# A change to a kernel

A Trainium2 kernel in raw Bass. Each change is traced through the code before it is run; then its result is given, and at the end why.

## The inputs

From the reference program:

~~~python
D_MODEL = 1024
BATCH = 1
SEQ = 256
DEPTH = 1
CHUNK = 64
D_MIX = 2 * D_MODEL
SSD_WIDTH = D_MIX // 2
SSD_HEAD_DIM = 64
SSD_HEADS = SSD_WIDTH // SSD_HEAD_DIM
SSD_GROUPS = 2
SSD_HPG = SSD_HEADS // SSD_GROUPS
SSD_STATE = 128
SSD_CONV = 4
SSD_CONV_CH = SSD_WIDTH + 2 * SSD_GROUPS * SSD_STATE
SC_WIDTH = D_MIX - SSD_WIDTH
SC_GROUP_DIM = 64
SC_GROUPS = SC_WIDTH // SC_GROUP_DIM
SC_CONV = 3
IN_COLS = SSD_WIDTH + SSD_CONV_CH + SSD_HEADS + 3 * SC_WIDTH
N_EXPERT_GROUPS = 4
EXPERTS_PER_GROUP = 8
N_EXPERTS = N_EXPERT_GROUPS * EXPERTS_PER_GROUP
TOP_K_IN_GROUP = 2
D_FF_EXPERT = D_MODEL // 2
EXPERT_BLOCK = 128
EPS = 1e-6
D_MIX_2 = D_MODEL
D_LRU = D_MIX_2 // 2
LRU_BLOCKS = 8
LRU_BLOCK = D_LRU // LRU_BLOCKS
CONV_WIDTH = 4
LRU_C = 8.0
GLA_HEADS = 4
GLA_DV = (D_MIX_2 - D_LRU) // GLA_HEADS
GLA_DK = GLA_DV // 2
GLA_K = GLA_HEADS * GLA_DK
GLA_V = GLA_HEADS * GLA_DV
GATE_RANK = 16
GATE_TAU = 16.0
D_FF = ((8 * D_MODEL // 3 + 255) // 256) * 256
def setup_inputs(seed=0):
    out = dict(first_inputs(seed))
    for name, value in second_inputs(seed + 1).items():
        if name != "x":
            out[name + "_2"] = value
    return out
def setup_inputs(seed=0):
    import zlib
    import numpy as np
    out = dict(_drawn_inputs(seed))
    spreads = {}
    factors = {'norm1_2': 2.931,
     'lru_ba_2': 42.729,
     'lru_bi_2': 33.63,
     'gla_b_alpha_2': 8.0,
     'gla_norm_2': 6.733,
     'norm2_2': 4.272,
     'final_norm_2': 7.755,
     'conv_b_2': 4.27}
    for name, (base, spread) in spreads.items():
        noise = np.random.default_rng([zlib.crc32(name.encode()), seed]).standard_normal(out[name].shape)
        drawn = base * np.exp(spread * noise) if base else spread * noise
        out[name] = __import__('jax').numpy.asarray(drawn.astype(out[name].dtype))
    for name, factor in factors.items():
        out[name] = (out[name] * factor).astype(out[name].dtype)
    return out
~~~

## The kernel

This version passes the check below. Parts that the changes do not touch are left out, as marked.

~~~python
from contextlib import ExitStack
import numpy as np
import concourse.bass as bass
from concourse import mybir
F32 = mybir.dt.float32
F32R = mybir.dt.float32r
I32 = mybir.dt.int32
ALU = mybir.AluOpType
ACT = mybir.ActivationFunctionType
AX_X = mybir.AxisListType.X
P = 128
T = 256
TB = T // P
D = 1024
KC = D // P
EPS = 1e-6
# ... lines 17 to 19 left out
XC = XBC // P
# ... lines 21 to 23 left out
NG, EPG, NE, FF = 4, 8, 32, 512
CAP = 32
ROUND = NE * CAP
# ... lines 27 to 34 left out
SLOTS = 6
# ... lines 36 to 47 left out
def bcast(ap, shape):
    return ap.broadcast_to(shape)
# ... lines 50 to 52 left out
def build(nc, ctx, x, w, out, stop=9):
    def sb(name, shape, dt=F32, where=ctx):
        return where.enter_context(nc.sbuf_tensor(name, shape, dt))
    def sem(name):
        return ctx.enter_context(nc.semaphore(name))
# ... lines 58 to 64 left out
    res = sb("res", [P, TB, D])
    ident = sb("ident", [P, P])
    m_le = sb("m_le", [P, P])
    m_gt = sb("m_gt", [P, P])
    ones = sb("ones", [P, P])
    blk64 = sb("blk64", [P, P])
    iota_f = sb("iota_f", [P, P])
    iota_p = sb("iota_p", [P, 1])
# ... lines 73 to 78 left out
    w_rt = sb("w_rt", [P, KC, NG + NE])
    w_al = sb("w_al", [RANK + 1, 256])
    sm = sb("sm", [P, 96])
    rounds_i = sb("rounds_i", [1, 2], I32)
    sp4 = sb("sp4", [P, 8, LC])
    bank = [ctx.enter_context(nc.psum_tensor(f"bank{i}", [P, 512], F32)) for i in range(8)]
    ph = ExitStack()
# ... lines 86 to 96 left out
    adt = sb("adt", [P, 8, TB, HEADS], where=ph)
    ef = sb("ef", [P, 2, HEADS], where=ph)
# ... lines 99 to 126 stand in the diff
    k_tok = sb("k_tok", [P, TB, 256], where=ph)
    v_tok = sb("v_tok", [P, TB, 512], where=ph)
# ... lines 129 to 134 left out
    gnorm = sb("gnorm", [P, P], where=ph)
# ... lines 136 to 142 left out
    def cols_unit(wt, *spans):
        u = len(units)
        parts, at = [], 0
        for c0, n in spans:
            dst = whole(u).rearrange("p (k n) -> p k n", k=KC)[:, :, at:at + n]
# ... lines 148 to 153 left out
        dst = whole(u)[:, 0:n * D].rearrange("p (k n) -> p k n", k=n)
        src = wt[chunk * P:(chunk + n) * P, :].rearrange("(k p) n -> p k n", p=P)
# ... lines 156 to 184 left out
    UA, GA = len(units), len(grans)
# ... lines 186 to 196 left out
    G_FF = len(grans)
# ... lines 198 to 213 left out
    GEND = len(grans)
    assert (UA, GA) == (15, 60) and sorted(GO) == list(range(FC)), sorted(GO)
    ld_x = sem("ld_x")
    ld_par = sem("ld_par")
    landed = [sem(f"landed{s}") for s in range(SLOTS)]
# ... lines 219 to 224 stand in the diff
    act_chain = sem("act_chain")
    pool_chain = sem("pool_chain")
    par_turned = sem("par_turned")
    par_ready = sem("par_ready")
    ss_act = sem("ss_act")
    ms_ready = sem("ms_ready")
    rstd_ready = sem("rstd_ready")
    nrm_dve = sem("nrm_dve")
    nrm_act = sem("nrm_act")
# ... lines 234 to 281 left out
    res_mix = sem("res_mix")
    stored = sem("stored")
    ld_fgain = sem("ld_fgain")
    lt_ready = sem("lt_ready")
    tok_turned = sem("tok_turned")
    tok_act = sem("tok_act")
    tok_dve = sem("tok_dve")
# ... lines 289 to 296 stand in the diff
    xt_kept = sem("xt_kept")
    gu_raw = sem("gu_raw")
# ... lines 299 to 306 left out
    moe_added = sem("moe_added")
    res_moe = sem("res_moe")
    res_mid = sem("res_mid")
    lam_ready = sem("lam_ready")
    c_const = sem("c_const")
    c_mask = sem("c_mask")
    ld_c = sem("ld_c")
# ... lines 314 to 350 left out
    res_mix2 = sem("res_mix2")
# ... lines 352 to 355 left out
    res_ffn = sem("res_ffn")
# ... lines 357 to 360 left out
    neg_half = sm[:, 8:24]
    N_ROWS_A = sum(tile == 0 for _, tile, _, _ in PROWS)
    N_SMALL = len(PROWS) + 3 + 2 + 1 + NG + 2
    def counter(semaphore):
        n = [0]
        def link(eng, ins):
            n[0] += 1
            ins.then_inc(semaphore, 1)
# ... lines 369 to 376 stand in the diff
        link_dve(dve, nc.vector.tensor_tensor_reduce(
            out=dst[:, 1, :], in0=src[:, 1, :], in1=src[:, 1, :], scale=1.0, scalar=0.0,
            op0=ALU.mult, op1=ALU.add, accum_out=sm[:, 1:2]))
        dve.wait_ge(ss_act, n + 1)
        nc.vector.tensor_scalar(sm[:, 2:4], sm[:, 0:2], 1.0 / D, EPS, ALU.mult, ALU.add).then_inc(ms_ready, 1)
        dve.wait_ge(rstd_ready, n + 1)
        nc.vector.tensor_scalar(dst[:, 0, :], src[:, 0, :], sm[:, 4:5], None, ALU.mult).then_inc(nrm_dve, 1)
    def norm_pool(pool, n):
        pool.wait_ge(ms_ready, n + 1)
        nc.gpsimd.tensor_tensor(sm[:, 4:6], sm[:, 2:4], neg_half[:, 0:2], ALU.pow).then_inc(rstd_ready, 1)
    def turn_pe(pe, n, t, src):
        pe.wait_ge(nrm_act, n + 1)
        pe.wait_ge(nrm_dve, n + 1)
        for c in range(KC):
            if t == 0 and TURN_BANK[c] == 4:
                pe.wait_ge(par_ready, 1)
            for b in range(TB):
                mm = nc.tensor.transpose(bank[TURN_BANK[c]][:, b * P:(b + 1) * P], src[:, b, c * P:(c + 1) * P], ident[:, :])
            mm.then_inc(turned, 1)
# ... lines 396 to 438 left out
    def turn_gran(pe, g, dst, a, t=None):
# ... lines 440 to 448 left out
    def flow_gran(pe, g, dsts, a, k0):
# ... lines 450 to 458 left out
        mm.then_inc(gran_used, 1)
# ... lines 460 to 465 left out
    def row_gran(pe, g, banks, a_chunk, first, last, free=None):
        pe.wait_ge(split_lo, g + 1)
        pe.wait_ge(split_hi, g + 1)
        for b in range(TB):
            for half in range(2):
                if free is not None:
                    pe.wait_ge(free[0], free[1] + 2 * b + half)
                for i, (wt, x_part) in enumerate(PASSES):
# ... lines 474 to 486 stand in the diff
        link_pool(pool, nc.gpsimd.tensor_tensor(u2, u, u, ALU.mult))
# ... lines 488 to 512 left out
        for name, tile, row, n in PROWS:
# ... lines 514 to 532 left out
    def _(sp):
        sp.dma_start(res[:, :, :], x.rearrange("(b p) d -> p b d", p=P)).then_inc(ld_x, 16)
        sp.wait_ge(ld_par, 16 * N_ROWS_A)
        for u in range(UA):
# ... lines 537 to 541 left out
            if u < 2:
                sp.wait_ge(*unit_landed(u))
            if u == 1:
                load_small(sp)
        if stop == 1:
            sp.wait_ge(res_mix, 1)
            sp.dma_start(out.rearrange("(b p) d -> p b d", p=P), res[:, :, :]).then_inc(stored, 16)
            sp.wait_ge(stored, 16)
            return
        def load_expert(x, e, of_pair, free):
            s = E_SLOT[of_pair]
            for n, name in enumerate(("w_gate", "w_up", "w_down")):
                if free is not None and n != 1:
                    sp.wait_ge(gu_raw if n == 0 else ye_raw, free)
# ... lines 556 to 558 left out
        for i in range(2):
            for s in range(3):
                u = max(u for u in range(UA) if u % SLOTS == E_SLOT[i] + s)
# ... lines 562 to 567 stand in the diff
        sp.wait_ge(routed, 1)
        n_rounds = sp.value_load(rounds_i[0:1, 0:1], min_val=1, max_val=T // CAP)
        with sp.If(n_rounds > 1):
# ... lines 571 to 574 left out
        if stop in (2, 3):
            sp.wait_ge(res_moe if stop == 2 else res_mid, 1)
            sp.dma_start(out.rearrange("(b p) d -> p b d", p=P), res[:, :, :]).then_inc(stored, 16)
            sp.wait_ge(stored, 16)
            return
        before_last = sp.value_load(rounds_i[0:1, 1:2], min_val=NE - 1, max_val=NE * T // CAP - 1)
        for u in range(UA, len(units)):
            s = u % SLOTS
            if u < UA + SLOTS:
                sp.wait_ge(ye_raw if s % 3 == 2 else gu_raw, before_last if s >= 3 else before_last + 1)
            else:
                sp.wait_ge(split_hi, last_gran[u - SLOTS] + 1)
# ... lines 587 to 592 stand in the diff
            sp.wait_ge(stored, 16)
            return
        for b in range(TB):
            sp.wait_ge(out_ready, b + 1)
            sp.dma_start(out[b * P:(b + 1) * P, :], nrm[:, b, :]).then_inc(stored, 16)
        sp.wait_ge(stored, 16 * TB)
    @block.gpsimd
    def _(pool):
        def mask(tile, op, step, mult, base=0):
# ... lines 602 to 694 left out
        log1p_pool(pool, sp4[:, 2, :], sp4[:, 3, :], sp4[:, 4, :], sp4[:, 5, :], sp4[:, 6, :])
# ... lines 696 to 721 stand in the diff
        act.wait_ge(ld_x, 16)
        norm_act(act, 0, res, xdt)
        act.wait_ge(par_turned, 1)
        nc.scalar.activation(par[:, 0:ROWS_A], bank[4][:, 0:ROWS_A], ACT.Copy).then_inc(par_ready, 1)
        act.wait_ge(par_ready, 1)
        turn_act(act, 0, "norm_mix")
        def copy_xbc(i):
            act.wait_ge(gran_used, i + 1)
# ... lines 730 to 734 left out
            nc.scalar.activation(cv[:, i % 3, :], bank[i % 4][:, 0:T], ACT.Copy,
                                 scale=pcol("ssd_conv_w", 3 * XC + i)).then_inc(xbc_copied, 1)
        def silu_xbc(i):
            act.wait_ge(conv_done, i + 1)
            dst = cv[:, i % 3, :] if i < KC else bc_t[:, i - KC, :]
            nc.scalar.activation(dst, cv[:, i % 3, :], ACT.Silu, bias=pcol("ssd_conv_b", i)).then_inc(silu_done, 1)
        def keep_x(i):
            act.wait_ge(x_turned, i + 1)
            src = bank[4 + i % 2][:, 0:T].rearrange("p (b c) -> p b c", b=TB)
# ... lines 744 to 837 left out
                    hi_ssd(n + 2 * (g == G_WO + 3))
# ... lines 839 to 846 stand in the diff
                                 scale=pcol("norm_ffn", c)).then_inc(tok_act, 1)
        act.wait_ge(margin, 1)
        nc.scalar.activation(r8[:, 5, :, 0:NG], r8[:, 4, :, 0:NG], ACT.Exp).then_inc(exp_ready, 1)
        act.wait_ge(margin, 2)
        nc.scalar.activation(r1[:, 5, :], r1[:, 4, :], ACT.Exp).then_inc(exp_ready, 1)
        act.wait_ge(routed, 1)
        n_rounds = act.value_load(rounds_i[0:1, 0:1], min_val=1, max_val=T // CAP)
        def expert_act(x, e):
# ... lines 855 to 857 left out
            nc.scalar.activation(h_t[:, :], bank[4][:, 0:P], ACT.Copy).then_inc(ht_kept, 1)
            act.wait_ge(ye_raw, x + 1)
            for j in range(2):
                ins = nc.scalar.activation(y_e[CAP * e:CAP * (e + 1), 256 * j:256 * (j + 1)],
                                           bank[2][CAP * j:CAP * (j + 1), 0:256], ACT.Copy)
            ins.then_inc(ye_act, 1)
        with act.Fori(0, n_rounds) as r:
# ... lines 865 to 882 stand in the diff
        turn_act(act, 1, "norm1_2")
# ... lines 884 to 890 left out
        for g in range(GA + 2, G_FF):
            hi(act, g)
            if g == GA + 2:
                act.wait_ge(c_mask, 1)
                act.wait_ge(z_raw, 1)
                nc.scalar.activation(z_t[0:RANK, :], bank[7][0:RANK, 0:T], ACT.Copy).then_inc(zt_kept, 1)
            if GA + 2 <= g < GA + 6:
                c = g - GA - 2
                act.wait_ge(gran_used, GA + c + 1)
                nc.scalar.activation(lpad[:, c, 3:T + 3], bank[c][:, 0:T], ACT.Copy).then_inc(lx_copied, 1)
# ... lines 901 to 945 left out
            if G_LG + 2 <= g < G_LG + 6:
                c = g - G_LG - 2
                act.wait_ge(gran_used, G_LG + c + 1)
                nc.scalar.activation(lgate[:, c, :], bank[c][:, 0:T], ACT.Gelu_apprx_tanh).then_inc(lgate_kept, 1)
            if g == G_LG + 3:
                act.wait_ge(o_raw, 1)
                act.wait_ge(upd_raw, 1)
                for n in range(2):
                    nc.scalar.activation(v_tok[:, n, :], bank[4 + n][:, :], ACT.Square).then_inc(o_sq, 1)
            if G_LG + 4 <= g < G_LG + 8:
                c = g - G_LG - 4
                act.wait_ge(lru_prod, c + 1)
                nc.scalar.activation(act_q[:, 0, c, :], nrm[:, 1, c * T:(c + 1) * T], ACT.Copy).then_inc(lru_hi, 1)
            if g == G_WO2 + 4:
                for b in range(TB):
                    act.wait_ge(gla_turned, b + 1)
                    nc.scalar.activation(act_q[:, 0, 4:8, b * P:(b + 1) * P],
                                         bank[6 + b][:, :].rearrange("p (c t) -> p c t", c=4), ACT.Copy)\
# ... lines 964 to 975 stand in the diff
            hi(act, g)
            for f in range(FC):
                if g == GU[f] + 2:
                    act.wait_ge(gran_used, GU[f] + 1)
# ... lines 980 to 982 left out
                if g == GU[f] + 3:
                    act.wait_ge(f_prod, f + 1)
                    if f >= 8:
# ... lines 986 to 992 stand in the diff
        dve.wait_ge(const_ready, 1)
        link_dve(dve, nc.vector.memset(sm[:, 24:25], EPS))
        norm_dve(dve, 0, res, xdt)
# ... lines 996 to 1010 left out
        def conv_xbc(i):
            dve.wait_ge(xbc_copied, i + 1)
            for tap in range(3):
                ins = nc.vector.scalar_tensor_tensor(out=cv[:, i % 3, :], in0=pad[:, i % 3, tap:tap + T],
# ... lines 1015 to 1104 left out
        for g in range(GA):
# ... lines 1106 to 1136 left out
            for h in range(2):
                for n in range(2 * h, 2 * h + 2):
                    if g == (G_SC + 21, G_WO)[h]:
                        norm_y(n)
                    if g == (G_SC + 22, G_WO + 1)[h]:
# ... lines 1142 to 1152 stand in the diff
            nc.vector.tensor_scalar(tok_t[:, c, :], bank[c % 4][:, 0:T], pcol("norm_ffn", c), None,
                                    ALU.mult).then_inc(tok_dve, 1)
        def by_token(v, n):
            return bcast(v.unsqueeze(2), [P, TB, n])
        def first_max(v, top, n, eq, at, best, hot):
            link_dve(dve, nc.vector.tensor_reduce(top, v, AX_X, ALU.max))
            link_dve(dve, nc.vector.tensor_tensor(eq, v, by_token(top, n), ALU.is_equal))
            link_dve(dve, nc.vector.scalar_tensor_tensor(
                out=at, in0=eq, scalar=-100.0, in1=bcast(iota_f[:, 0:n].unsqueeze(1), [P, TB, n]),
                op0=ALU.mult, op1=ALU.add))
# ... lines 1163 to 1172 stand in the diff
        def by_group(v):
            return v.rearrange("p b (g e) -> p b g e", g=NG)
        def over_experts(v):
# ... lines 1176 to 1182 stand in the diff
        first_max(r8[:, 6, :, :], r1[:, 2, :], EPG, r8[:, 2, :, :], r8[:, 3, :, :], r1[:, 7, :], r8[:, 7, :, :])
        link_dve(dve, nc.vector.scalar_tensor_tensor(out=r8[:, 8, :, :], in0=r8[:, 7, :, :], scalar=-3e38,
                                                     in1=r8[:, 6, :, :], op0=ALU.mult, op1=ALU.add))
        first_max(r8[:, 8, :, :], r1[:, 3, :], EPG, r8[:, 2, :, :], r8[:, 3, :, :], r1[:, 7, :], r8[:, 9, :, :])
        nc.vector.tensor_tensor(r1[:, 4, :], r1[:, 3, :], r1[:, 2, :], ALU.subtract).then_inc(margin, 1)
# ... lines 1188 to 1190 left out
        nc.vector.tensor_tensor(rt[:, 4, :, :], rt[:, 2, :, :], rt[:, 3, :, :], ALU.add).then_inc(member, 1)
# ... lines 1192 to 1194 left out
        link_dve(dve, nc.vector.tensor_scalar(r1[:, 6, :], r1[:, 5, :], 1.0, None, ALU.add))
        link_dve(dve, nc.vector.tensor_tensor(r1[:, 6, :], r1[:, 6, :], r1[:, 1, :], ALU.mult))
# ... lines 1197 to 1253 stand in the diff
                for s in range(2):
                    k = 8 * r + 2 * i + s
                    for half in range(2):
                        dve.wait_ge(xt_raw, 2 * k + half + 1)
                        nc.vector.tensor_tensor(
                            x_t[:, s, 4 * half:4 * half + 4, :],
# ... lines 1260 to 1266 stand in the diff
                        dve.wait_ge(gate_silu, x + 1)
                        nc.vector.tensor_tensor(h_e[:, :], h_e[:, :], bank[0][:, P:2 * P], ALU.mult)\
                          .then_inc(h_ready, 1)
                        dve.wait_ge(ye_raw, x + 1)
                        for j in range(2, 4):
                            ins = nc.vector.tensor_copy(y_e[CAP * e:CAP * (e + 1), 256 * j:256 * (j + 1)],
                                                        bank[2][CAP * j:CAP * (j + 1), 0:256])
# ... lines 1274 to 1298 stand in the diff
        for g in range(GA, GA + 2):
            lo(dve, g)
# ... lines 1301 to 1304 left out
        def conv_lru(c):
            dve.wait_ge(lx_copied, c + 1)
            dve.wait_ge(c_mask, 1)
            for tap in range(4):
                wc = pcol("conv_w_2", tap * LC + c)
                src = lpad[:, c, tap:tap + T]
# ... lines 1311 to 1314 left out
                ins = nc.vector.scalar_tensor_tensor(out=lx[:, c, :], in0=src, scalar=wc, in1=lx[:, c, :],
# ... lines 1316 to 1319 left out
        for g in range(GA + 2, G_FF):
# ... lines 1321 to 1379 left out
            if g == G_LG + 4:
# ... lines 1381 to 1387 left out
                for n in range(2):
                    v = v_tok[:, n, :].rearrange("p (c d) -> p c d", c=4)
                    gv = g_tok[:, :, :].rearrange("p b (c q d) -> p q (b c) d", c=2, q=2)[:, n]
                    ins = nc.vector.tensor_tensor(v, v, gv, ALU.mult)
                ins.then_inc(gla_ready, 1)
# ... lines 1393 to 1401 left out
            if g == G_WO2 + 4:
                for b in range(TB):
                    dve.wait_ge(gla_hi, b + 1)
                    nc.vector.tensor_tensor(act_q[:, 1, 4:8, b * P:(b + 1) * P],
# ... lines 1406 to 1415 stand in the diff
            lo(dve, g)
        turn_dve(dve, 2, "norm2_2")
        for g in range(G_FF + 2, GEND):
            lo(dve, g)
            for f in range(FC):
# ... lines 1421 to 1423 left out
                                            ALU.mult).then_inc(f_prod, 1)
                if g == GU[f] + 3:
# ... lines 1426 to 1438 stand in the diff
        pe.wait_ge(ld_par, 16 * N_ROWS_A)
# ... lines 1440 to 1564 left out
        for g in range(G_WO, GA):
# ... lines 1566 to 1576 left out
            row_gran(pe, g, bank[0:4], a, g == G_WO, g == GA - 1, (b_used, 5) if g == G_WO else None)
            if g < G_WO + 3:
# ... lines 1579 to 1602 stand in the diff
        nc.tensor.matmul(bank[5][:, 0:NE], m_lt[:, :], rt[:, 4, 0, :], start=True, stop=True)
        for o, last in ((NE, m_lt), (2 * NE, ones)):
# ... lines 1605 to 1621 stand in the diff
                                o = (4 * half + c) * P
                                mm = nc.tensor.matmul(bank[5 + half][:, c * P:(c + 1) * P], tok[:, b, o:o + P],
# ... lines 1624 to 1629 stand in the diff
                        turn = 16 * r + 4 * i + 2 * s + e // 2 + 1
# ... lines 1631 to 1641 left out
                        nc.tensor.transpose(bank[4][:, 0:P], h_e[:, :], ident[:, :]).then_inc(ht_raw, 1)
# ... lines 1643 to 1653 left out
                                                      start=(c == 0), stop=(c == FF // P - 1))
# ... lines 1655 to 1660 stand in the diff
                        nc.tensor.matmul(bank[M_BANK[q]][:, :], gmat[:, s, b * P:(b + 1) * P],
                                         y_e[:, half * 512:(half + 1) * 512], start=True, stop=True)\
# ... lines 1663 to 1670 stand in the diff
        def lru_gates(c):
            pe.wait_ge(lx_ready, c + 1)
            if c == 0:
                pe.wait_ge(ld_c, 16 * 5)
# ... lines 1675 to 1748 left out
        for g in range(G_WO2, G_FF):
# ... lines 1750 to 1755 left out
            if c == 2:
                pe.wait_ge(gla_ready, 1)
                for b in range(TB):
                    for h in range(4):
                        o = (2 * b + h // 2) * P
                        mm = nc.tensor.transpose(bank[6 + b][:, h * P:(h + 1) * P], v_tok[:, h % 2, o:o + P],
                                                 ident[:, :])
# ... lines 1763 to 1770 stand in the diff
        out_of = {g: f for f, g in GO.items()}
        for g in range(G_FF, GEND):
# ... lines 1773 to 1799 left out
~~~

## The check

Each version is built for the chip and then run in the instruction-level simulator with its race detector on. The run must end, and the outputs must be finite and agree with the reference within bounds. A version can fail by a data race, a semaphore race, a deadlock, NaN or inf, wrong values, a read of memory that it has not written, or a refusal by the build. The simulator fills memory that was never written with NaN and refuses most reads of bytes that still belong to an earlier tile.

## Change 1, to the kernel above

~~~diff
--- before.py
+++ after.py
@@ -99,28 +99,28 @@
     ph.close()
     ph = ExitStack()
     tok = sb("tok", [P, TB, D], where=ph)
-    moe = sb("moe", [P, TB, D], where=ph)
     x_t = sb("x_t", [P, 2, KC, P], where=ph)
     tok_t = x_t[:, :, :, :].rearrange("p a c t -> p (a c t)").rearrange("p (c t) -> p c t", c=KC)
     y_e = sb("y_e", [P, D], where=ph)
     fgain = sb("fgain", [P, D], where=ph)
     onehot = sb("onehot", [P, 2, TB, P], where=ph)
+    gated = sb("gated", [P, 2, TB, P], where=ph)
+    gtmp = sb("gtmp", [P, TB, P], where=ph)
     gmat = sb("gmat", [P, 2, T], where=ph)
-    gtmp = sb("gtmp", [P, 2, T], where=ph)
     h_e = sb("h_e", [P, P], where=ph)
     h_t = sb("h_t", [P, P], where=ph)
-    rows = sb("rows", [P, 4, T], where=ph)
     pos = sb("pos", [P, TB, 4], where=ph)
-    diag = y_e[:, :].rearrange("p (b k j) -> p b k j", b=TB, j=P)
-    rt = moe[:, 0, 0:12 * TB * NE].rearrange("p (n b e) -> p n b e", n=12, b=TB)
-    r8 = moe[:, 1, 0:16 * TB * EPG].rearrange("p (n b e) -> p n b e", n=16, b=TB)
-    r1 = moe[:, 1, 256:256 + 16 * TB].rearrange("p (n b) -> p n b", b=TB)
+    lgt = sb("lgt", [P, TB, NG + NE], where=ph)
+    rt = sb("rt", [P, 12, TB, NE], where=ph)
+    r8 = sb("r8", [P, 10, TB, EPG], where=ph)
+    r1 = sb("r1", [P, 16, TB], where=ph)
+    rank_i = sb("rank_i", [P, TB * NE + 1], I32, where=ph)
     m_lt = sb("m_lt", [P, P], where=ph)
     ph.close()
     ph = ExitStack()
-    nrm = sb("nrm", [P, TB, D], where=ph)
     lpad = sb("lpad", [P, LC, T + 3], where=ph)
     lx = sb("lx", [P, LC, T], where=ph)
+    nrm = sb("nrm", [P, TB, D], where=ph)
     lgate = sb("lgate", [P, LC, T], where=ph)
     lr = nrm[:, 0, :].rearrange("p (c t) -> p c t", c=LC)
     lru_w = sb("lru_w", [P, 2, LC, P], where=ph)
@@ -219,6 +219,7 @@
     const_ready = sem("const_ready")
     split_hi = sem("split_hi")
     split_lo = sem("split_lo")
+    bank_done = sem("bank_done")
     gran_used = sem("gran_used")
     landed_c = [sem(f"landed_c{s}") for s in range(SLOTS)]
     dve_chain = sem("dve_chain")
@@ -289,8 +290,8 @@
     logits_raw = sem("logits_raw")
     member = sem("member")
     rank_raw = sem("rank_raw")
-    diag_ready = sem("diag_ready")
-    rows_raw = sem("rows_raw")
+    gmat_raw = sem("gmat_raw")
+    gmat_kept = sem("gmat_kept")
     routed = sem("routed")
     built = sem("built")
     xt_raw = sem("xt_raw")
@@ -369,8 +370,10 @@
             eng.wait_ge(semaphore, n[0])
         return link
     link_dve, link_act, link_pool = counter(dve_chain), counter(act_chain), counter(pool_chain)
-    def norm_act(act, n, src, dst):
+    def norm_act(act, n, src, dst, block_1=None):
         nc.scalar.activation(dst[:, 0, :], src[:, 0, :], ACT.Square, accum_out=sm[:, 0:1]).then_inc(ss_act, 1)
+        if block_1 is not None:
+            act.wait_ge(*block_1)
         act.wait_ge(rstd_ready, n + 1)
         nc.scalar.activation(dst[:, 1, :], src[:, 1, :], ACT.Copy, scale=sm[:, 5:6]).then_inc(nrm_act, 1)
     def norm_dve(dve, n, src, dst):
@@ -474,13 +477,19 @@
                     mm = nc.tensor.matmul(banks[2 * b + half][:, :], a_chunk[:, x_part, b * P:(b + 1) * P],
                                           wt[:, g % 2, half * 512:(half + 1) * 512],
                                           start=(first and i == 0), stop=(last and i == 2))
+                if last and 2 * b + half < 3:
+                    mm.then_inc(bank_done, 1)
         mm.then_inc(gran_used, 1)
-    def add_res(dve, banks, done):
+    def add_res(dve, n, g, banks, done):
         for b in range(TB):
             for half in range(2):
                 r = res[:, b, half * 512:(half + 1) * 512]
+                if 2 * b + half < 3:
+                    dve.wait_ge(bank_done, 3 * n + 2 * b + half + 1)
+                else:
+                    dve.wait_ge(gran_used, g + 1)
                 ins = nc.vector.tensor_tensor(r, r, banks[2 * b + half][:, :], ALU.add)
-        ins.then_inc(done, 1)
+            ins.then_inc(done, 1)
     def small(i, n):
         return adt[:, i, :, :]
     def log1p_pool(pool, u, u2, q, dst, add):
@@ -562,6 +571,8 @@
                 sp.wait_ge(split_hi, last_gran[u] + 1)
                 sp.wait_ge(split_lo, last_gran[u] + 1)
             load_expert(i, i, i, None)
+        sp.wait_ge(res_mix, 2)
+        sp.dma_start(fgain[:, :], w["final_norm"].partition_broadcast(P)).then_inc(ld_fgain, 16)
         with sp.Fori(1, NE // 2) as j:
             for i in range(2):
                 load_expert(2 * j + i, 2 * j + i, i, 2 * j + i - 1)
@@ -587,6 +598,14 @@
                 sp.wait_ge(split_lo, last_gran[u - SLOTS] + 1)
             for dst, src in units[u]:
                 sp.dma_start(dst, src).then_inc(landed_c[s], 16)
+            if u == UA + SLOTS - 1:
+                sp.wait_ge(c_const, 1)
+                for n, name in enumerate(("lru_wa_2", "lru_wi_2")):
+                    for q in range(2):
+                        lo_, hi_ = 64 * q, 64 * q + 64
+                        sp.dma_start(lru_w[lo_:hi_, n, :, lo_:hi_],
+                                     w[name].rearrange("(c q) i j -> q i c j", q=2)[q]).then_inc(ld_c, 16)
+                sp.dma_start(gnorm[:, :], w["gla_norm_2"].partition_broadcast(P)).then_inc(ld_c, 16)
         if stop == 4:
             sp.wait_ge(res_mix2, 1)
             sp.dma_start(out.rearrange("(b p) d -> p b d", p=P), res[:, :, :]).then_inc(stored, 16)
@@ -696,26 +715,25 @@
         nc.gpsimd.tensor_scalar(sp4[:, 7, :], sp4[:, 5, :], -4.0, None, ALU.mult).then_inc(lam_ready, 1)
         if stop == 1:
             return
-        pool.wait_ge(res_mix, 1)
+        pool.wait_ge(res_mix, 2)
         link_pool(pool, nc.gpsimd.memset(m_lt[:, :], 1.0))
         nc.gpsimd.affine_select(out=m_lt[:, :], in_=m_lt[:, :], compare_op=ALU.is_gt, fill=0.0, base=0,
                                 pattern=[[1, P]], channel_multiplier=-1).then_inc(lt_ready, 1)
         norm_pool(pool, 1)
-        norm_pool(pool, 2)
+        pool.wait_ge(ms_ready, 3)
+        nc.gpsimd.tensor_tensor(sm[:, 80:84], sm[:, 76:80], neg_half[:, 0:4], ALU.pow).then_inc(rstd_ready, 1)
         if stop <= 3:
             return
         pool.wait_ge(res_mid, 1)
         nc.gpsimd.memset(lru_w[:, :, :, :], 0.0).then_inc(c_const, 1)
-        norm_pool(pool, 3)
         link_pool(pool, nc.gpsimd.memset(lpad[:, :, 0:3], 0.0))
         link_pool(pool, nc.gpsimd.memset(z_t[:, :], 1.0))
         link_pool(pool, nc.gpsimd.tensor_tensor(m_gtc[:, :], m_gt[:, :], blk64[:, :], ALU.mult))
         nc.gpsimd.memset(sm[:, 64:65], 1.0).then_inc(c_mask, 1)
         pool.wait_ge(o_ms, 1)
         nc.gpsimd.tensor_tensor(sm[:, 56:64], sm[:, 48:56], neg_half[:, 0:8], ALU.pow).then_inc(o_rstd, 1)
+        norm_pool(pool, 3)
         norm_pool(pool, 4)
-        if stop >= 5:
-            norm_pool(pool, 5)
     @block.scalar
     def _(act):
         load_rows(act, 0)
@@ -839,8 +857,7 @@
         if stop == 1:
             return
         act.wait_ge(res_mix, 1)
-        act.dma_start(fgain[:, :], w["final_norm"].partition_broadcast(P)).then_inc(ld_fgain, 16)
-        norm_act(act, 1, res, tok)
+        norm_act(act, 1, res, tok, (res_mix, 2))
         for c in range(0, KC, 2):
             act.wait_ge(tok_turned, c + 1)
             nc.scalar.activation(tok_t[:, c, :], bank[c % 4][:, 0:T], ACT.Copy,
@@ -865,18 +882,16 @@
             with act.Fori(0, NE // 4) as k:
                 for e in range(4):
                     expert_act(NE * r + 4 * k + e, e)
+        act.wait_ge(moe_added, NE * n_rounds + 1)
+        spare = x_t[:, :, :, :].rearrange("p a c t -> p a (c t)")
+        for b in range(TB):
+            nc.scalar.activation(spare[:, b, :], res[:, b, :], ACT.Square, accum_out=sm[:, 72 + b:73 + b])
         act.wait_ge(res_moe, 1)
-        norm_act(act, 2, res, tok)
+        nc.scalar.activation(y_e[:, :], tok[:, 0, :], ACT.Square, accum_out=sm[:, 74:75]).then_inc(ss_act, 1)
+        act.wait_ge(rstd_ready, 3)
+        nc.scalar.activation(nrm[:, 1, :], tok[:, 1, :], ACT.Copy, scale=sm[:, 83:84]).then_inc(nrm_act, 1)
         if stop <= 3:
             return
-        act.wait_ge(c_const, 1)
-        for n, name in enumerate(("lru_wa_2", "lru_wi_2")):
-            for q in range(2):
-                lo_, hi_ = 64 * q, 64 * q + 64
-                act.dma_start(lru_w[lo_:hi_, n, :, lo_:hi_],
-                              w[name].rearrange("(c q) i j -> q i c j", q=2)[q]).then_inc(ld_c, 16)
-        act.dma_start(gnorm[:, :], w["gla_norm_2"].partition_broadcast(P)).then_inc(ld_c, 16)
-        norm_act(act, 3, res, nrm)
         nc.scalar.activation(ws_hi[:, :, :], w_z[:, :, :], ACT.Copy).then_inc(narrow_hi, 1)
         for g in range(GA, GA + 2):
             hi(act, g)
@@ -964,12 +979,11 @@
                       .then_inc(gla_hi, 1)
         if stop == 4:
             act.wait_ge(res_mix2, 1)
-            norm_act(act, 4, res, nrm)
             return
         for g in range(G_FF, G_FF + 2):
             hi(act, g)
         act.wait_ge(res_mix2, 1)
-        norm_act(act, 4, res, nrm)
+        norm_act(act, 3, res, nrm, (res_mix2, 2))
         act.dma_start(fg2, w["final_norm_2"].partition_broadcast(P)).then_inc(ld_gain2, 16)
         turn_act(act, 2, "norm2_2")
         for g in range(G_FF + 2, GEND):
@@ -986,7 +1000,7 @@
                         act.wait_ge(gran_used, GO[f - 8] + 1)
                     nc.scalar.activation(act_q[:, 0, f % 8, :], lx[:, f % 4, :], ACT.Copy).then_inc(f_hi, 1)
         act.wait_ge(res_ffn, 1)
-        norm_act(act, 5, res, nrm)
+        norm_act(act, 4, res, nrm, (res_ffn, 2))
     @block.vector
     def _(dve):
         dve.wait_ge(ld_x, 16)
@@ -1142,11 +1156,10 @@
                         scale_y(n)
                     if g == (G_WO + 1, G_WO + 3)[h]:
                         lo_ssd(n)
-        dve.wait_ge(gran_used, GA)
-        add_res(dve, bank[0:4], res_mix)
+        add_res(dve, 0, GA - 1, bank[0:4], res_mix)
         if stop == 1:
             return
-        dve.wait_ge(res_mix, 1)
+        dve.wait_ge(res_mix, 2)
         norm_dve(dve, 1, res, tok)
         for c in range(1, KC, 2):
             dve.wait_ge(tok_turned, c + 1)
@@ -1163,10 +1176,10 @@
             link_dve(dve, nc.vector.tensor_reduce(best, at, AX_X, ALU.min))
             link_dve(dve, nc.vector.tensor_tensor(hot, at, by_token(best, n), ALU.is_equal))
         dve.wait_ge(logits_raw, 1)
-        lg = bank[6][:, 0:TB * 64].rearrange("p (b n) -> p b n", b=TB)
-        glog, g_hot = r8[:, 0, :, 0:NG], r8[:, 1, :, 0:NG]
-        nc.vector.tensor_copy(rt[:, 0, :, :], lg[:, :, NG:NG + NE])
-        link_dve(dve, nc.vector.tensor_copy(glog, lg[:, :, 0:NG]))
+        glog, elog, g_hot = lgt[:, :, 0:NG], lgt[:, :, NG:NG + NE], r8[:, 1, :, 0:NG]
+        for b in range(TB):
+            ins = nc.vector.tensor_copy(lgt[:, b, :], bank[6 + b][:, 0:NG + NE])
+        link_dve(dve, ins)
         first_max(glog, r1[:, 0, :], NG, r8[:, 2, :, 0:NG], r8[:, 3, :, 0:NG], r1[:, 7, :], g_hot)
         nc.vector.tensor_tensor(r8[:, 4, :, 0:NG], glog, by_token(r1[:, 0, :], NG), ALU.subtract)\
           .then_inc(margin, 1)
@@ -1176,7 +1189,7 @@
             return bcast(v.unsqueeze(3), [P, TB, NG, EPG])
         def over_groups(v):
             return bcast(v.unsqueeze(2), [P, TB, NG, EPG])
-        link_dve(dve, nc.vector.tensor_tensor(by_group(rt[:, 1, :, :]), by_group(rt[:, 0, :, :]),
+        link_dve(dve, nc.vector.tensor_tensor(by_group(rt[:, 1, :, :]), by_group(elog),
                                               over_experts(g_hot), ALU.mult))
         link_dve(dve, nc.vector.tensor_reduce(r8[:, 6, :, :], rt[:, 1, :, :].rearrange("p b (g e) -> p b e g", g=NG),
                                               AX_X, ALU.add))
@@ -1197,57 +1210,59 @@
         link_dve(dve, nc.vector.reciprocal(pos[:, :, 2], r1[:, 6, :]))
         link_dve(dve, nc.vector.tensor_tensor(pos[:, :, 3], pos[:, :, 2], r1[:, 5, :], ALU.mult))
         dve.wait_ge(rank_raw, 1)
-        nc.vector.tensor_copy(rt[:, 6, 0, :], bank[5][:, 2 * NE:3 * NE])
-        link_dve(dve, nc.vector.tensor_copy(rt[:, 5, :, :],
-                                            bank[5][:, 0:2 * NE].rearrange("p (b e) -> p b e", b=TB)))
-        nc.vector.tensor_reduce(r1[:, 8, 0:1], rt[:, 6, 0, :], AX_X, ALU.max)
-        link_dve(dve, nc.vector.tensor_scalar(rt[:, 7, :, :], rt[:, 5, :, :], float(CAP), None, ALU.is_ge))
-        link_dve(dve, nc.vector.tensor_scalar(r1[:, 9, 0:1], r1[:, 8, 0:1], float(CAP), 1.0, ALU.is_gt, ALU.add))
-        for n in range(2, T // CAP):
-            nc.vector.scalar_tensor_tensor(out=rt[:, 7, :, :], in0=rt[:, 5, :, :], scalar=float(CAP * n),
-                                           in1=rt[:, 7, :, :], op0=ALU.is_ge, op1=ALU.add)
-            link_dve(dve, nc.vector.scalar_tensor_tensor(
-                out=r1[:, 9, 0:1], in0=r1[:, 8, 0:1], scalar=float(CAP * n), in1=r1[:, 9, 0:1],
-                op0=ALU.is_gt, op1=ALU.add))
-        nc.vector.tensor_copy(rounds_i[:, 0:1], r1[0:1, 9, 0:1])
-        nc.vector.tensor_scalar(rounds_i[:, 1:2], r1[0:1, 9, 0:1], float(NE), -1.0, ALU.mult, ALU.add)
+        ranks, places = rt[:, 5:8, :, :].rearrange("p n b e -> p (n b e)"), \
+            rt[:, 8:11, :, :].rearrange("p n b e -> p (n b e)")
+        n_all = TB * NE + 1
+        nc.vector.tensor_copy(ranks[:, 0:n_all - 1], bank[5][:, 0:TB * NE])
+        link_dve(dve, nc.vector.tensor_reduce(r1[:, 8, 0:1], bank[5][:, 2 * NE:3 * NE], AX_X, ALU.max))
+        link_dve(dve, nc.vector.tensor_scalar(ranks[:, n_all - 1:n_all], r1[:, 8, 0:1], -1.0, None, ALU.add))
+        link_dve(dve, nc.vector.tensor_copy(rank_i[:, :], ranks[:, 0:n_all]))
+        link_dve(dve, nc.vector.tensor_scalar(rank_i[:, :], rank_i[:, :], CAP - 1, None, ALU.bitwise_and))
+        link_dve(dve, nc.vector.tensor_copy(places[:, 0:n_all], rank_i[:, :]))
         link_dve(dve, nc.vector.scalar_tensor_tensor(
-            out=rt[:, 8, :, :], in0=rt[:, 7, :, :], scalar=float(ROUND - CAP), in1=rt[:, 5, :, :],
+            out=places[:, 0:n_all], in0=places[:, 0:n_all], scalar=-1.0, in1=ranks[:, 0:n_all],
             op0=ALU.mult, op1=ALU.add))
+        slot = ranks[:, 0:TB * NE].rearrange("p (b e) -> p b e", b=TB)
+        full = places[:, 0:TB * NE].rearrange("p (b e) -> p b e", b=TB)
+        link_dve(dve, nc.vector.scalar_tensor_tensor(out=slot, in0=full, scalar=float(NE - 1), in1=slot,
+                                                     op0=ALU.mult, op1=ALU.add))
         link_dve(dve, nc.vector.scalar_tensor_tensor(
-            out=rt[:, 8, :, :], in0=bcast(iota_f[:, 0:NE].unsqueeze(1), [P, TB, NE]), scalar=float(CAP),
-            in1=rt[:, 8, :, :], op0=ALU.mult, op1=ALU.add))
+            out=slot, in0=bcast(iota_f[:, 0:NE].unsqueeze(1), [P, TB, NE]), scalar=float(CAP), in1=slot,
+            op0=ALU.mult, op1=ALU.add))
         for choice in range(2):
-            link_dve(dve, nc.vector.tensor_tensor(rt[:, 9 + choice, :, :], rt[:, 2 + choice, :, :],
-                                                  rt[:, 8, :, :], ALU.mult))
-            link_dve(dve, nc.vector.tensor_reduce(pos[:, :, choice], rt[:, 9 + choice, :, :], AX_X, ALU.add))
-        for b in range(TB):
-            nc.vector.tensor_tensor(diag[:, b, :, :], bcast(ident[:, :].unsqueeze(1), [P, 4, P]),
-                                    bcast(pos[:, b, :].unsqueeze(2), [P, 4, P]), ALU.mult).then_inc(diag_ready, 1)
-        nc.vector.memset(moe[:, :, :], 0.0).then_inc(routed, 1)
-        for b in range(TB):
-            dve.wait_ge(rows_raw, b + 1)
-            ins = nc.vector.tensor_copy(rows[:, :, b * P:(b + 1) * P],
-                                        bank[b][:, :].rearrange("p (k j) -> p k j", k=4))
-        ins.then_inc(moe_added, 1)
-        dve.wait_ge(moe_added, 1)
-        def build_group(s, last):
+            ins = nc.vector.tensor_tensor(rt[:, 2 + choice, :, :], rt[:, 2 + choice, :, :], slot, ALU.mult)
+        link_dve(dve, ins)
+        for choice in range(2):
+            ins = nc.vector.tensor_reduce(pos[:, :, choice], rt[:, 2 + choice, :, :], AX_X, ALU.add)
+        link_dve(dve, ins)
+        last = places[0:1, n_all - 1:n_all]
+        nc.vector.tensor_scalar(rounds_i[:, 0:1], last, 1.0 / CAP, 1.0, ALU.mult, ALU.add)
+        nc.vector.tensor_scalar(rounds_i[:, 1:2], last, float(NE - 1), None, ALU.add).then_inc(routed, 1)
+        def build_group(s, before):
+            def place(b, choice, dst, gate):
+                nc_args = (dst, iota_f[:, :], pos[:, b, choice:choice + 1])
+                if gate:
+                    return nc.vector.tensor_scalar(*nc_args, pos[:, b, 2 + choice:3 + choice], ALU.is_equal, ALU.mult)
+                return nc.vector.tensor_scalar(*nc_args, None, ALU.is_equal)
             for b in range(TB):
-                nc.vector.tensor_scalar(onehot[:, s, b, :], iota_f[:, :], pos[:, b, 0:1], None, ALU.is_equal)
-            for c in range(2):
-                ins = nc.vector.scalar_tensor_tensor(out=gtmp[:, c, :], in0=rows[:, c, :], scalar=iota_p[:, 0:1],
-                                                     in1=rows[:, 2 + c, :], op0=ALU.is_equal, op1=ALU.mult)
+                ins = place(b, 0, onehot[:, s, b, :], False)
             ins.then_inc(built, 1)
-            dve.wait_ge(built, 3 * last + 1)
+            dve.wait_ge(built, 4 * before + 1)
             for b in range(TB):
-                nc.vector.scalar_tensor_tensor(out=onehot[:, s, b, :], in0=iota_f[:, :], scalar=pos[:, b, 1:2],
-                                               in1=onehot[:, s, b, :], op0=ALU.is_equal, op1=ALU.add)
-            nc.vector.tensor_tensor(gmat[:, s, :], gtmp[:, 0, :], gtmp[:, 1, :], ALU.add).then_inc(built, 1)
-            dve.wait_ge(built, 3 * last + 2)
-            nc.vector.tensor_scalar(rows[:, 0:2, :], rows[:, 0:2, :], -float(P), None, ALU.add)
+                ins = nc.vector.scalar_tensor_tensor(out=onehot[:, s, b, :], in0=iota_f[:, :],
+                                                     scalar=pos[:, b, 1:2], in1=onehot[:, s, b, :],
+                                                     op0=ALU.is_equal, op1=ALU.add)
+            ins.then_inc(built, 1)
+            for b in range(TB):
+                place(b, 0, gated[:, s, b, :], True)
+                ins = place(b, 1, gtmp[:, b, :], True)
+            ins.then_inc(built, 1)
+            dve.wait_ge(built, 4 * before + 3)
+            nc.vector.tensor_tensor(gated[:, s, :, :], gated[:, s, :, :], gtmp[:, :, :], ALU.add)
             nc.vector.tensor_scalar(pos[:, :, 0:2], pos[:, :, 0:2], -float(P), None, ALU.add).then_inc(built, 1)
         build_group(0, 0)
-        dve.wait_ge(built, 3)
+        nc.vector.memset(sm[:, 67:68], 0.0).then_inc(moe_added, 1)
+        dve.wait_ge(built, 4)
         n_rounds = dve.value_load(rounds_i[0:1, 0:1], min_val=1, max_val=T // CAP)
         with dve.Fori(0, n_rounds) as r:
             with dve.Fori(0, NE // 8) as i:
@@ -1260,7 +1275,9 @@
                             bank[5 + half][:, :].rearrange("p (c j) -> p c j", c=4),
                             bcast(par[:, PCOLS["norm_ffn"] + 4 * half:PCOLS["norm_ffn"] + 4 * half + 4].unsqueeze(2),
                                   [P, 4, P]), ALU.mult).then_inc(xt_kept, 1)
-                    dve.wait_ge(built, 3 * k + 3)
+                    dve.wait_ge(gmat_raw, k + 1)
+                    nc.vector.tensor_copy(gmat[:, s, :], bank[5][:, 0:T]).then_inc(gmat_kept, 1)
+                    dve.wait_ge(built, 4 * k + 4)
                     build_group(1 - s, k + 1)
                     for e in range(4):
                         x = 4 * k + e
@@ -1274,25 +1291,29 @@
                         ins.then_inc(ye_dve, 1)
                     for q in range(4):
                         b, half = divmod(q, 2)
-                        v = moe[:, b, half * 512:(half + 1) * 512]
+                        v = res[:, b, half * 512:(half + 1) * 512]
                         dve.wait_ge(moe_raw, 4 * k + q + 1)
                         nc.vector.tensor_tensor(v, v, bank[M_BANK[q]][:, :], ALU.add).then_inc(moe_added, 1)
         dve.wait_ge(moe_added, NE * n_rounds + 1)
-        nc.vector.tensor_tensor(res[:, :, :], res[:, :, :], moe[:, :, :], ALU.add).then_inc(res_moe, 1)
-        if stop == 2:
-            return
-        dve.wait_ge(res_moe, 1)
-        norm_dve(dve, 2, res, tok)
         dve.wait_ge(ld_fgain, 16)
-        dve.wait_ge(nrm_dve, 3)
-        dve.wait_ge(nrm_act, 3)
         for b in range(TB):
-            ins = nc.vector.tensor_tensor(res[:, b, :], tok[:, b, :], fgain[:, :], ALU.mult)
+            nc.vector.tensor_tensor(tok[:, b, :], res[:, b, :], fgain[:, :], ALU.mult).then_inc(res_moe, 1)
+        dve.wait_ge(res_moe, 2)
+        link_dve(dve, nc.vector.tensor_tensor_reduce(
+            out=fgain[:, :], in0=tok[:, 1, :], in1=tok[:, 1, :], scale=1.0, scalar=0.0,
+            op0=ALU.mult, op1=ALU.add, accum_out=sm[:, 75:76]))
+        dve.wait_ge(ss_act, 3)
+        nc.vector.tensor_scalar(sm[:, 76:78], sm[:, 72:74], 1.0 / D, EPS, ALU.mult, ALU.add)
+        link_dve(dve, nc.vector.tensor_scalar(sm[:, 78:80], sm[:, 74:76], 1.0 / D, None, ALU.mult))
+        nc.vector.scalar_tensor_tensor(out=sm[:, 78:80], in0=sm[:, 76:78], scalar=EPS, in1=sm[:, 78:80],
+                                       op0=ALU.mult, op1=ALU.add).then_inc(ms_ready, 1)
+        dve.wait_ge(rstd_ready, 3)
+        nc.vector.tensor_scalar(nrm[:, 0, :], tok[:, 0, :], sm[:, 82:83], None, ALU.mult).then_inc(nrm_dve, 1)
+        for b in range(TB):
+            ins = nc.vector.tensor_scalar(res[:, b, :], tok[:, b, :], sm[:, 80 + b:81 + b], None, ALU.mult)
         ins.then_inc(res_mid, 1)
         if stop == 3:
             return
-        dve.wait_ge(res_mid, 1)
-        norm_dve(dve, 3, res, nrm)
         dve.wait_ge(narrow_hi, 2)
         nc.vector.tensor_tensor(ws_lo[:, :, :], w_z[:, :, :], ws_hi[:, :, :].bitcast(F32),
                                 ALU.subtract).then_inc(narrow_lo, 1)
@@ -1406,10 +1427,9 @@
                                             bank[6 + b][:, :].rearrange("p (c t) -> p c t", c=4),
                                             act_q[:, 0, 4:8, b * P:(b + 1) * P].bitcast(F32), ALU.subtract)\
                       .then_inc(gla_lo, 1)
-        dve.wait_ge(gran_used, G_FF)
-        add_res(dve, bank[0:4], res_mix2)
-        dve.wait_ge(res_mix2, 1)
-        norm_dve(dve, 4, res, nrm)
+        add_res(dve, 1, G_FF - 1, bank[0:4], res_mix2)
+        dve.wait_ge(res_mix2, 2)
+        norm_dve(dve, 3, res, nrm)
         if stop == 4:
             return
         for g in range(G_FF, G_FF + 2):
@@ -1426,13 +1446,12 @@
                     dve.wait_ge(f_hi, f + 1)
                     nc.vector.tensor_tensor(act_q[:, 1, f % 8, :], lx[:, f % 4, :],
                                             act_q[:, 0, f % 8, :].bitcast(F32), ALU.subtract).then_inc(f_lo, 1)
-        dve.wait_ge(gran_used, GEND)
-        add_res(dve, bank[4:8], res_ffn)
-        dve.wait_ge(res_ffn, 1)
-        norm_dve(dve, 5, res, nrm)
+        add_res(dve, 2, GEND - 1, bank[4:8], res_ffn)
+        dve.wait_ge(res_ffn, 2)
+        norm_dve(dve, 4, res, nrm)
         dve.wait_ge(ld_gain2, 16)
         for b in range(TB):
-            dve.wait_ge(nrm_dve if b == 0 else nrm_act, 6)
+            dve.wait_ge(nrm_dve if b == 0 else nrm_act, 5)
             nc.vector.tensor_tensor(nrm[:, b, :], nrm[:, b, :], fg2, ALU.mult).then_inc(out_ready, 1)
     @block.tensor
     def _(pe):
@@ -1579,24 +1598,23 @@
                 sum_sc(1, g - G_WO + 1)
         if stop == 1:
             return
-        pe.wait_ge(res_mix, 1)
+        pe.wait_ge(res_mix, 2)
         pe.wait_ge(nrm_act, 2)
         pe.wait_ge(nrm_dve, 2)
-        for c in range(KC):
-            if c >= 4:
-                if c % 2 == 0:
-                    pe.wait_ge(tok_act, (c - 4) // 2 + 1)
-                else:
-                    pe.wait_ge(tok_dve, (c - 5) // 2 + 1)
-            for b in range(TB):
-                mm = nc.tensor.transpose(bank[c % 4][:, b * P:(b + 1) * P], tok[:, b, c * P:(c + 1) * P], ident[:, :])
-            mm.then_inc(tok_turned, 1)
-        pe.wait_ge(tok_act, KC // 2)
-        pe.wait_ge(tok_dve, KC // 2)
-        for b in range(TB):
-            for k in range(KC):
-                mm = nc.tensor.matmul(bank[6][:, b * 64:b * 64 + NG + NE], tok_t[:, k, b * P:(b + 1) * P],
-                                      w_rt[:, k, :], start=(k == 0), stop=(k == KC - 1))
+        for c in range(KC + 2):
+            if c < KC:
+                if c >= 4:
+                    pe.wait_ge(*((tok_act, (c - 4) // 2 + 1) if c % 2 == 0 else (tok_dve, (c - 5) // 2 + 1)))
+                for b in range(TB):
+                    mm = nc.tensor.transpose(bank[c % 4][:, b * P:(b + 1) * P], tok[:, b, c * P:(c + 1) * P],
+                                             ident[:, :])
+                mm.then_inc(tok_turned, 1)
+            if c >= 2:
+                k = c - 2
+                pe.wait_ge(tok_act if k % 2 == 0 else tok_dve, k // 2 + 1)
+                for b in range(TB):
+                    mm = nc.tensor.matmul(bank[6 + b][:, 0:NG + NE], tok_t[:, k, b * P:(b + 1) * P],
+                                          w_rt[:, k, :], start=(k == 0), stop=(k == KC - 1))
         mm.then_inc(logits_raw, 1)
         pe.wait_ge(lt_ready, 1)
         pe.wait_ge(member, 1)
@@ -1605,17 +1623,13 @@
             nc.tensor.matmul(bank[5][:, o:o + NE], ones[:, :], rt[:, 4, 0, :], start=True, stop=False)
             mm = nc.tensor.matmul(bank[5][:, o:o + NE], last[:, :], rt[:, 4, 1, :], start=False, stop=True)
         mm.then_inc(rank_raw, 1)
-        for b in range(TB):
-            pe.wait_ge(diag_ready, b + 1)
-            nc.tensor.matmul(bank[b][:, :], ones[:, :], diag[:, b, :, :], start=True, stop=True)\
-              .then_inc(rows_raw, 1)
         pe.wait_ge(routed, 1)
         n_rounds = pe.value_load(rounds_i[0:1, 0:1], min_val=1, max_val=T // CAP)
         with pe.Fori(0, n_rounds) as r:
             with pe.Fori(0, NE // 8) as i:
                 for s in range(2):
                     k = 8 * r + 2 * i + s
-                    pe.wait_ge(built, 3 * k + 3)
+                    pe.wait_ge(built, 4 * k + 2)
                     for half in range(2):
                         for c in range(4):
                             for b in range(TB):
@@ -1624,6 +1638,10 @@
                                                       onehot[:, s, b, :], start=(b == 0), stop=(b == TB - 1))
                         mm.then_inc(xt_raw, 1)
                     pe.wait_ge(xt_kept, 2 * k + 2)
+                    pe.wait_ge(built, 4 * k + 4)
+                    for b in range(TB):
+                        mm = nc.tensor.transpose(bank[5][:, b * P:(b + 1) * P], gated[:, s, b, :], ident[:, :])
+                    mm.then_inc(gmat_raw, 1)
                     for e in range(4):
                         x = 4 * k + e
                         s0 = E_SLOT[e % 2]
@@ -1655,6 +1673,7 @@
                         mm.then_inc(ye_raw, 1)
                     pe.wait_ge(ye_act, 4 * k + 4)
                     pe.wait_ge(ye_dve, 4 * k + 4)
+                    pe.wait_ge(gmat_kept, k + 1)
                     for q in range(4):
                         b, half = divmod(q, 2)
                         pe.wait_ge(moe_added, 4 * k + (2 if q == 3 else 1))
@@ -1663,8 +1682,7 @@
                           .then_inc(moe_raw, 1)
         if stop <= 3:
             return
-        pe.wait_ge(res_mid, 1)
-        turn_pe(pe, 3, 1, nrm)
+        turn_pe(pe, 2, 1, nrm)
         pe.wait_ge(turn_lo, 2 * KC)
         pe.wait_ge(narrow_lo, 2)
         narrow_gran(pe, bank[7][0:RANK, 0:T]).then_inc(z_raw, 1)
@@ -1763,8 +1781,8 @@
                     mm.then_inc(gla_turned, 1)
         if stop == 4:
             return
-        pe.wait_ge(res_mix2, 1)
-        turn_pe(pe, 4, 2, nrm)
+        pe.wait_ge(res_mix2, 2)
+        turn_pe(pe, 3, 2, nrm)
         in_of = {}
         for f in range(FC):
             in_of[GU[f] - 1], in_of[GU[f]] = (f, 0), (f, 1)
~~~

### Trace

1. Hunks in order.
 - Phase-two buffers: `moe` and `rows` go; `gated`, `lgt`, `rt`, `r8`, `r1`, `rank_i` become tensors and `gtmp` shrinks.
 - Phase three is reordered to `lpad`, `lx`, `nrm`.
 - Semaphores `bank_done`, `gmat_raw`, `gmat_kept` replace `diag_ready`, `rows_raw`.
 - `norm_act` gains `block_1`; `row_gran` and `add_res` work per bank.
 - SP takes the `fgain`, `lru_w` and `gnorm` loads.
 - Pool: wait `res_mix` 2, a four-column pow, `norm_pool(3)` moved.
 - ACT: squares into `x_t` and `y_e`, then `nrm`.
 - DVE: slot arithmetic with `bitwise_and`, a four-step `build_group`, `moe` sums into `res`, a fused double norm.
 - PE: logits interleaved into banks 6 and 7, a transpose of `gated` into bank 5, renumbered waits.

2. Space: 12288 bytes leave (`moe`, `rows`). Added are `gated` 2048, `lgt` 288, `rt` 3072, `r8` 640, `r1` 128 and `rank_i` 260, and `gtmp` loses 1024. Phase two shrinks. `r8` goes up to index 9 of 10, and `rt` and `r1` fit.

3. `bank_done`: a last `row_gran` call increments after each of its first three banks, and the fourth bank's final matmul carries `gran_used`. `add_res` n=0 waits 1, 2, 3, then `gran_used` GA; n=1 waits 4, 5, 6; n=2 waits 7, 8, 9. The Trainium skill states that matmuls complete in program order, so a bank's last matmul covers that bank. DVE reads one bank while PE writes another, so no bank conflict arises. Each instruction carries one increment.

4. Does the early Square in `norm_act` harm anything? At `res_mix` 1 ACT reads `res[:, 0, :]`, which is finished, and writes `tok[:, 0, :]`, while PE may still run block 1 of the last granule. PE then reads `a_chunk` and `wt`. Whether either lies under the first 4096 bytes of the phase is in lines left out. `act_q` and the granule buffers also serve phase three, which suggests they sit outside the phases, but the printed lines do not settle it. Block 1 is read by ACT only after `act.wait_ge(*block_1)` and `rstd_ready`. Pool, DVE and PE wait for 2.

5. Logits: PE trip c=0 transposes to bank 0; c=2 also multiplies k=0 after `tok_act` 1; c=4 reuses bank 0 after `tok_act` 1, then needs `tok_act` 2, which chunk 2 gives; c=9 does k=7 after `tok_dve` 4. No wait looks ahead. The accumulations for b=0 and b=1 lie in separate banks, so one start does not clear the other's bits. DVE copies both banks after `logits_raw`.

6. Slots: `ranks` is 192 contiguous columns and 65 are used. Columns 0 to 63 come from bank 5; column 64 is max-1, at least 15 because 512 choices fall on 32 experts. `rank_i` ANDs with 31, and `places` becomes rank minus rank mod 32. For rank 40: places 32, slot 40 + 31·32 = 1032, plus 32e; the old form gave 40 + 992 + 32e, the same. For max 33: last = 32, rounds 2, second value 63 = 32·2-1. Dependent steps go through `link_dve`. Could the integer immediate be taken as an fp32 pattern? The Trainium skill has a bit-vector immediate as a raw 32-bit pattern, which gives 31. `rounds_i` and `pos` are finished at `routed`.

7. `build_group`: group k raises `built` to 4k+1 through 4k+4. The second one-hot step waits 4k+1; the sum `gated + gtmp` waits 4k+3; PE gathers at 4k+2 and transposes at 4k+4. k=0: 2 and 4, produced before the loop. k=5: 22 and 24, produced during group 4. The last trip builds one unused group. The two pointer scalars are both fp32.

8. Reuse inside the loop: `onehot[1-s]` was read in group k-1, ahead of the `xt_raw` values DVE has passed; `gated[1-s]` ahead of `gmat_raw` k; `gmat[s]` ahead of group k-2's `moe_raw`. Bank 5 is transposed into after `xt_kept` 2k+2, copied by DVE, and released by `gmat_kept` k+1 before the next gather. The transpose puts slots on partitions and tokens on columns, which is what the combining matmul wants.

9. `moe_added` starts at 1 from the memset of `sm[:, 67:68]`. Group 0 waits 1, and 2 for q=3; group 7 waits 29 and 30; the round ends at 33 = 32+1. Adding to `res` is ordered after ACT's read for norm 1: `nrm_act` 2, PE, `logits_raw`, DVE. No removed wait is missed here; the old `tok_act` and `tok_dve` finals are met at k=6 and k=7.

10. Fused norm: columns 76:78 hold ms+eps, columns 78:80 mean(tok²) + eps·(ms+eps). Powers give r and the combined factor, which equals normalising `tok·r` with its own eps. `ss_act` 3 follows both Squares into `spare` and the one into `y_e`, in ACT's FIFO. `fgain` is overwritten after `res_moe` 2, so after both multiplies. Norm counters then run to 5, matching `nrm_dve if b == 0 else nrm_act, 5`.

11. Phase overlap, relative bytes: `tok` 0-8192, `x_t` 8192-16384, `y_e` 16384-20480. `lpad` is 0-4144, `lx` to 8240, `nrm` to 16432. `nrm` therefore misses `tok`, its live source, and covers `x_t` plus 48 bytes of `y_e`. DVE writes `nrm[:, 0, :]` after `ss_act` 3; ACT writes block 1 after its own Squares. Padding by a few bytes keeps this order.

12. `nrm_dve` 3 fires before DVE rereads `tok` for `res`. Can `lpad` be written meanwhile? Pool waits `res_mid`; ACT at `g == GA + 2` waits `c_mask`, which Pool raises after `res_mid`. The memset columns of `lpad` end by byte 3120, below ACT's source `tok[:, 1, :]`. `lx` waits `lx_copied`, behind that ACT read. `lru_w` lies over `fgain`, behind `res_mid`.

13. PE lost `res_mid` ahead of the turn, but `nrm_dve` 3 follows DVE's last bank reads and `nrm_act` 3 follows ACT's. SP blocks on `c_const` only after six units; `res_mid` needs none of the later ones. `ld_c` still receives five loads, 80. The `fgain` load waits `res_mix` 2, which needs only units already issued.

14. Weighing: no printed line fails. The riskiest new access is ACT's and Pool's write of `lpad` over `tok`, closed by `act.wait_ge(c_mask, 1)` and `pool.wait_ge(res_mid, 1)`. What remains open is the early `tok[:, 0, :]` write against PE's last matmuls, whose operand placement is unseen; a data race there would be the likeliest failure. The forecast is a pass.

Verdict before the run: it passes the check (chance of passing: 78 in 100).

### Result

The version passed the check.

## Why change 1 passed

A near version failed with a data race:

~~~text
RaceCondition: Single-core race (core 0)
WRITE(x_t) without proper synchronization with prior op WRITE(x_t) which is Activation instruction #312, but this WRITE is only synchronized with Activation instructions through #311.
Prior Instruction I-956 : ACT Activation wait:S[moe_added]>=R[Activation_tmp_953] out=[dt.float32@x_t_set:[[2048, 128], [1, 1024]], dt.float32@sm_set+72:[[96, 128], [1, 1]]] in=[dt.float32@res_set:[[2048, 128], [1, 1024]], 0, 1, 0] func=ActivationFunctionType.Square 
[cut]
~~~

From that version to this one:

~~~diff
--- before.py
+++ after.py
@@ -1301,5 +1301,5 @@
         dve.wait_ge(res_moe, 2)
         link_dve(dve, nc.vector.tensor_tensor_reduce(
-            out=x_t[:, 0, :, :].rearrange("p c t -> p (c t)"), in0=tok[:, 1, :], in1=tok[:, 1, :], scale=1.0, scalar=0.0,
+            out=fgain[:, :], in0=tok[:, 1, :], in1=tok[:, 1, :], scale=1.0, scalar=0.0,
             op0=ALU.mult, op1=ALU.add, accum_out=sm[:, 75:76]))
         dve.wait_ge(ss_act, 3)
~~~

The easiest place to break is the scratch output of the second norm's sum of squares. ACT waits only for `moe_added`, then writes two Squares into `spare`, a view of `x_t`. DVE passes the same `moe_added` wait, the `fgain` load and its own `res_moe` 2. None of these reports that ACT's Squares are done; the first wait that does is `dve.wait_ge(ss_act, 3)`, which follows the reduce.

In the passing code `out=fgain[:, :]` keeps the reduce off ACT's bytes. No printed ACT instruction there touches `fgain`, `ld_fgain` 16 orders its load, and `dve.wait_ge(res_moe, 2)` orders DVE's two reads before the overwrite.

The near version wrote the reduce into `x_t[:, 0, :, :]`. Its message names the earlier write: an Activation Square waiting on `moe_added`, with outputs `x_t_set` and `sm_set+72`, which is the `b = 0` Square. The later WRITE is synchronised only through Activation instruction #311, one short of #312. The printed part of the message gives that WRITE no id; the only line that differs makes it the DVE reduce.

The deciding rule, from the message, is that two engines' writes to the same bytes need an ordering, even though no printed line reads either scratch result. The near version's values on a chip are not run.

The trace in hindsight. Step 10 decided it: "`fgain` is overwritten after `res_moe` 2" is the line that matters, though step 14 called `lpad` over `tok` the riskiest access. The trace never weighed what an `x_t` scratch would do.

One false phrase, step 11: `nrm` "covers `x_t` plus 48 bytes of `y_e`". On its own figures `nrm` starts at 8240, so it covers 8144 of `x_t`'s 8192 bytes; the first 48 lie under `lx`. The conclusion stands.

Step 4 rested on left-out lines and a guess about where the operands lie; the pass shows that the checker finds no race there. Step 11's offsets assume that both phases start at the same address and pack without gaps, which the printed lines do not show.

To carry over. When a norm is split over two engines, check each engine's throwaway elementwise output as a real write: before sharing a scratch buffer, find a wait already passed that reports the other engine's write as done.
